# A change to a kernel

A Trainium2 kernel in raw Bass. Each change is traced through the code before it is run; then its result is given, and at the end why.

## The inputs

From the reference program:

~~~python
D_MODEL = 1024
BATCH = 1
SEQ = 512
DEPTH = 1
CHUNK = 64
EPS = 1e-6
NEG_INF = -1e30
CONV_CH = 512
CONV_K = 31
N_Q_HEADS = 8
N_KV_HEADS = 2
HEAD_DIM = 64
Q_GROUP = N_Q_HEADS // N_KV_HEADS
ATTN_WIDTH = N_Q_HEADS * HEAD_DIM
KV_WIDTH = N_KV_HEADS * HEAD_DIM
WINDOW = 128
WINDOW_CHUNKS = WINDOW // CHUNK
BAND = WINDOW_CHUNKS * CHUNK
N_BRANCH = 2
OFF_CONV = 0
OFF_Q = OFF_CONV + 2 * CONV_CH
OFF_K = OFF_Q + ATTN_WIDTH
OFF_V = OFF_K + KV_WIDTH
OFF_GATE = OFF_V + KV_WIDTH
IN_COLS = OFF_GATE + N_BRANCH * D_MODEL
PEER_HEADS = 8
PEER_NKEYS = 128
PEER_N = PEER_NKEYS * PEER_NKEYS
PEER_QDIM = 256
PEER_HALF = PEER_QDIM // 2
PEER_TOPK = 16
PEER_BLOCK = 128
N_MOD = 6
kernel_name = "hybrid_conv_swa_peer_block"
_drawn_inputs = setup_inputs
def setup_inputs(seed: int = 0) -> dict:
    key = jax.random.key(seed)
    ks = jax.random.split(key, 24)
    f32 = jnp.float32
    nrm = lambda k, shape, sc: jax.random.normal(k, shape, f32) * sc
    return {
        "x": nrm(ks[0], (BATCH, SEQ, D_MODEL), 1.0),
        "c": nrm(ks[1], (BATCH, D_MODEL), 1.0),
        "w_ada": nrm(ks[2], (DEPTH, D_MODEL, N_MOD * D_MODEL), D_MODEL ** -0.5),
        "b_ada": nrm(ks[3], (DEPTH, N_MOD * D_MODEL), 0.02),
        "g_norm1": 1.0 + nrm(ks[4], (DEPTH, D_MODEL), 0.02),
        "w_in": nrm(ks[5], (DEPTH, D_MODEL, IN_COLS), D_MODEL ** -0.5),
        "w_dw": nrm(ks[6], (DEPTH, CONV_K, CONV_CH), CONV_K ** -0.5),
        "b_dw": nrm(ks[7], (DEPTH, CONV_CH), 0.02),
        "ln_g": 1.0 + nrm(ks[8], (DEPTH, CONV_CH), 0.02),
        "ln_b": nrm(ks[9], (DEPTH, CONV_CH), 0.02),
        "w_conv_out": nrm(ks[10], (DEPTH, CONV_CH, D_MODEL), CONV_CH ** -0.5),
        "w_attn_out": nrm(ks[11], (DEPTH, ATTN_WIDTH, D_MODEL), ATTN_WIDTH ** -0.5),
        "attn_sinks": nrm(ks[12], (DEPTH, N_Q_HEADS), 0.5),
        "w_out": nrm(ks[13], (DEPTH, D_MODEL, D_MODEL), D_MODEL ** -0.5),
        "g_norm2": 1.0 + nrm(ks[14], (DEPTH, D_MODEL), 0.02),
        "w_pq": nrm(ks[15], (DEPTH, D_MODEL, PEER_HEADS * PEER_QDIM), D_MODEL ** -0.5),
        "sub_keys": nrm(ks[16], (DEPTH, PEER_HEADS, 2, PEER_NKEYS, PEER_HALF), PEER_HALF ** -0.5),
        "peer_u": nrm(ks[17], (DEPTH, PEER_N, D_MODEL), D_MODEL ** -0.5),
        "peer_v": nrm(ks[18], (DEPTH, PEER_N, D_MODEL), PEER_TOPK ** -0.5),
        "g_final": 1.0 + nrm(ks[19], (D_MODEL,), 0.02),
    }
def setup_inputs(seed=0):
    import zlib
    import numpy as np
    out = dict(_drawn_inputs(seed))
    spreads = {}
    factors = {'b_ada': 2.745,
     'g_norm1': 5.462,
     'b_dw': 6.081,
     'ln_g': 27.589,
     'ln_b': 27.118,
     'attn_sinks': 8.0,
     'g_norm2': 16.569,
     'g_final': 7.839}
    for name, (base, spread) in spreads.items():
        noise = np.random.default_rng([zlib.crc32(name.encode()), seed]).standard_normal(out[name].shape)
        drawn = base * np.exp(spread * noise) if base else spread * noise
        out[name] = jnp.asarray(drawn.astype(out[name].dtype))
    for name, factor in factors.items():
        out[name] = (out[name] * factor).astype(out[name].dtype)
    return out
~~~

## The kernel

This version passes the check below. Parts that the changes do not touch are left out, as marked.

~~~python
import math
import numpy as np
import concourse.bass as bass
from concourse import mybir
from contextlib import ExitStack
P = 128
D = 1024
T = 512
KT = D // P
TB = T // P
CT = 4
TAPS = 31
HEADS = 8
# ... lines 14 to 16 left out
PH = 8
NK = 128
# ... lines 19 to 21 left out
DOTS = 8
# ... lines 23 to 25 left out
DT = DB * P
XT = NK
HT = 32
PIECES = DT // HT
PRING = 2
EVERY = 4
EARLY = XT // EVERY
GAP = 11
GROUPS = DT // 4
BODY = 16
LATE = BODY - BODY // EVERY
TURNS = XT // BODY
# ... lines 38 to 49 left out
N_PROJ = N_LN + 2
N_WOUT = N_PROJ + KT
N_RMS2 = N_WOUT + KT
# ... lines 53 to 55 left out
def build(nc, stream, wada, skT, xT, cols, rows, biasd, identd, puT, pu, pv, gmat, hsave, out):
    f32, f32r, i32, u32 = mybir.dt.float32, mybir.dt.float32r, mybir.dt.int32, mybir.dt.uint32
    ALU, ACT, AX = mybir.AluOpType, mybir.ActivationFunctionType, mybir.AxisListType
    NEG = -3.0e38
    with ExitStack() as ctx:
        def sb(name, shape, dt=f32):
            return ctx.enter_context(nc.sbuf_tensor(name, shape, dt))
        def sem(name):
            return ctx.enter_context(nc.semaphore(name))
# ... lines 65 to 77 left out
        hT = big[:, 8 * D:12 * D].rearrange("p (k t) -> p k t", k=KT)
# ... lines 79 to 87 left out
        ones = sb("ones", [P, P])
# ... lines 89 to 93 left out
        std, rstd = stats[:, 0:T], stats[:, T:2 * T]
# ... lines 95 to 105 left out
        sq = att[:, 6 * T:8 * T].rearrange("p (a t) -> p a t", a=2)
# ... lines 107 to 151 left out
        def ada_count(i):
            return 16 * SLOT[:i + 1].count(SLOT[i])
# ... lines 154 to 161 left out
        w_dw = colv[:, 76:76 + CT * TAPS].rearrange("p (m k) -> p m k", m=CT)
        ccol = colv[:, 200:208]
        gfin = rowv[:, HEADS:HEADS + D]
        Q = mid[:, :]
        qh = Q[:, 0:4 * T].rearrange("p (e s t) -> p e s t", e=2, s=2)
        sc = Q[:, 4 * T:4 * T + 2 * 8 * NK].rearrange("p (e r n) -> p e r n", e=2, r=8)
        o1 = 4 * T + 2 * 8 * NK
        sc2 = Q[:, o1:o1 + 8 * NK].rearrange("p (r n) -> p r n", r=8)
# ... lines 170 to 172 left out
        A4 = attnT[:, :, :].rearrange("p m (b h k) -> p m b h k", h=PH, k=TOPK)
        bests, gw, isel, jsel = (A4[:, q] for q in range(4))
        eight = lambda o: att[:, o:o + TB * 2 * TOPK]
        vals, vidx = (eight(o).rearrange("p (b s k) -> p b s k", b=TB, s=2) for o in (0, 128))
# ... lines 177 to 180 left out
        vidx, pos, seg, low4, sh, mask, c15 = (a.bitcast(u32) for a in (vidx, pos, seg, low4, sh, mask, c15))
        diag = sq[:, :, :].rearrange("p a (q c) -> p (a q) c", c=P)
# ... lines 183 to 186 left out
        piece = big[:, 2 * D:10 * D].rearrange("p (a i t) -> p a i t", a=PRING, i=NK)
# ... lines 188 to 195 left out
        graw = att[:, 0:8 * DT].rearrange("p (s h a t) -> p s h a t", s=2, h=PIECES, a=4)
# ... lines 197 to 217 left out
        rden_ready = sem("rden_ready")
        consts = sem("consts")
        cond_ready = sem("cond_ready")
        tile_done = sem("tile_done")
        bank_free = [sem(f"bank_free{b}") for b in range(BANKS)]
# ... lines 223 to 228 stand in the diff
        gates_ready = sem("gates_ready")
        s_done, s_biased = sem("s_done"), sem("s_biased")
        nmx_ready, exp_done, p_ready = sem("nmx_ready"), sem("exp_done"), sem("p_ready")
        pt_done, pt_ready = sem("pt_done"), sem("pt_ready")
        o_done, o_ready = sem("o_done"), sem("o_ready")
        dve_step = sem("dve_step")
        dve_turn = sem("dve_turn")
# ... lines 236 to 240 left out
        sc_done, sc_ready, sc_free = sem("sc_done"), sem("sc_ready"), sem("sc_free")
# ... lines 242 to 247 left out
        piece_out = [sem(f"piece_out{k}") for k in range(PRING)]
# ... lines 249 to 262 left out
        def rest_after(n):
            return (n - GAP) * GROUPS // (EARLY + 1 - GAP) + 1
        def freed(eng, n):
            eng.wait_ge(bank_free[n % BANKS], n // BANKS + 1)
        block = ctx.enter_context(nc.Block())
        @block.sync
        def _(sp):
            sp.dma_start(colv[:, :], cols).then_inc(small_here, 16)
            def load_pair(p):
                if p >= P_WOUT:
                    sp.wait_ge(pair_begun, p + 2)
                elif p >= 4:
                    sp.wait_ge(pair_begun, p - 2)
                sp.dma_start(wring[:, p % 4, :, :, :].rearrange("p a b c -> p (a b c)"), stream[p, :, :]
                             ).then_inc(w_here[p % 4], 16)
            def load_ada(i):
                c = ada_before(i)
                if c in DIRECT:
                    sp.wait_ge(ada_eaten, DIRECT.index(c) + 1)
                elif c >= 0:
                    sp.wait_ge(ada_used, taken(c))
                sp.dma_start(ada_slot(i), wada[i, :, :]).then_inc(ada_here[SLOT[i]], 16)
            sp.dma_start(hT, xT).then_inc(x_here, 16)
            for i in range(2 * KT):
                load_ada(i)
                if i == 0:
                    sp.dma_start(ident[:, :], identd).then_inc(ident_here, 16)
# ... lines 290 to 300 left out
            sp.dma_start(rowv[:, :], rows).then_inc(late_here, 16)
            sp.wait_ge(ada_used, taken(3 * KT - 1))
            sp.dma_start(bias, biasd).then_inc(late_here, 16)
            for p in range(4, P_WOUT):
                load_pair(p)
            sp.wait_ge(s_done, TB * PAIRS)
# ... lines 307 to 318 left out
            sp.wait_ge(ada_used, taken(CHUNKS - 1))
            sp.dma_start(skw, skT).then_inc(skw_here, 16)
            for p in range(P_PQ, STREAM):
                load_pair(p)
            def load_u(n, e):
                sp.dma_start(uraw[:, e, :], puT[bass.ds(n, 1), :, :].rearrange("a p f -> (a p) f")
                             ).then_inc(u_here[e], 16)
            sp.wait_ge(pair_begun, STREAM - 2 + 4 + 1)
            for n in range(2):
                load_u(n, n)
            for n in range(2, GAP + 2):
                sp.wait_ge(ulo_gap, n - 1)
                load_u(n, n % 2)
            for p in range(GROUPS):
                for n in range(GAP, EARLY):
                    if rest_after(n) == p:
                        sp.wait_ge(ulo_early, n - GAP + 1)
                        load_u(n + 2, n % 2)
                if p % 8 == 7:
                    k = p // 8
                    sp.wait_ge(g_taken, p + 1 + 4)
                    sp.dma_start(gmat[k:k + 1, :, :].rearrange("a p f -> (a p) f"),
                                 piece[:, k % PRING, :, :].rearrange("p i t -> p (i t)")
                                 ).then_inc(piece_out[k % PRING], 16)
                if p == GROUPS - 5:
                    sp.wait_ge(piece_out[0], 16 * (PIECES // PRING))
                    sp.wait_ge(piece_out[1], 16 * (PIECES // PRING - 1))
                    for e in range(2):
                        sp.dma_start(vraw[:, e, :, :], pv[2 * e * P:(2 * e + 2) * P, :].rearrange("(a p) f -> p a f", p=P)
                                     ).then_inc(v_here[e], 16)
                    sp.dma_start(graw[:, 1, 0:PIECES - 1, :, :].rearrange("p h a t -> p h (a t)"),
                                 gmat[0:PIECES - 1, :, 0:4 * HT].rearrange("h p f -> p h f")).then_inc(g_here[1], 16)
            def load_v(g, e):
                sp.wait_ge(vlo_ready, g * BODY + 2 * e + 2)
                sp.dma_start(vraw[:, e % 2, :, :],
                             pv[bass.ds((g * BODY + 2 * e) * P, 2 * P), :].rearrange("(a p) f -> p a f", p=P)
                             ).then_inc(v_here[e % 2], 16)
            def load_g(g, q):
                sp.wait_ge(a_ready, g * BODY + 4 * q + 4)
                sp.dma_start(graw[:, (q + 1) % 2, :, :, :].rearrange("p h a t -> p h (a t)"),
                             gmat[:, :, bass.ds((g * BODY + 4 * q) * HT, 4 * HT)].rearrange("h p f -> p h f")
                             ).then_inc(g_here[(q + 1) % 2], 16)
# ... lines 361 to 366 stand in the diff
                        load_v(g, e)
                    for _ in range(1 if e % 2 else 2):
                        if not (last and i >= LATE - 2):
# ... lines 370 to 377 stand in the diff
                load_turn(g)
            for e in range(2):
                sp.wait_ge(h_saved[e], 16 * (TB + 1))
            sp.wait_ge(alo_ready, EVERY * (-(-4 * D // DT)) + 3)
            sp.dma_start(h_tok, hsave.rearrange("p (b d) -> p b d", b=TB)).then_inc(h_here, 16)
            load_turn(TURNS - 1, True)
            for b in range(TB):
                sp.wait_ge(y_out, b + 1)
                sp.dma_start(out[b * P:(b + 1) * P, :], yout[:, b, :]).then_inc(out_done, 16)
            sp.wait_ge(out_done, 16 * TB)
        @block.gpsimd
        def _(pool):
            nc.gpsimd.memset(ones[:, :], 1.0).then_inc(consts, 1)
# ... lines 391 to 393 left out
            nc.gpsimd.iota(iotan[:, :], pattern=[[1, NK]], base=0, channel_multiplier=0,
# ... lines 395 to 399 left out
            nc.gpsimd.sem_inc(sel_free, 1)
            STEPS = 9
            def select_half(h, e, half, done):
                n = [half * 5]
                def pstep(ins):
# ... lines 405 to 407 left out
                    nc.gpsimd.sem_inc(pool_turn, 1)
# ... lines 409 to 412 left out
                for w in (8, 4, 2):
                    pstep(nc.gpsimd.tensor_tensor(x[:, :, :, 0:w], x[:, :, :, 0:w], x[:, :, :, w:2 * w],
                                                  ALU.add))
                i = nc.gpsimd.tensor_tensor(dst[:, :, bass.ds(h, 1), :].rearrange("p b a k -> p b (a k)"),
                                            x[:, :, :, 0], x[:, :, :, 1], ALU.add)
# ... lines 418 to 425 left out
            def rest_gap(n):
                pool.wait_ge(uhi_ready, n + 1)
                nc.gpsimd.sem_inc(pool_turn, 1)
                nc.gpsimd.tensor_tensor(Us[:, n % 2, 1, :], uraw[:, n % 2, :], Us[:, n % 2, 0, :].bitcast(f32),
                                        ALU.subtract).then_inc(ulo_gap, 1)
            with pool.Fori(0, PH // 2 - 2) as h2:
                for e in range(2):
                    select(h2 * 2 + e, e, h2 * (2 * STEPS) + e * STEPS)
            select(PH - 4, 0, (PH - 4) * STEPS)
            rest_gap(0)
            rest_gap(1)
            pool.wait_ge(pos_ready, PH - 2)
            select_half(PH - 3, 1, 0, (PH - 3) * STEPS)
            rest_gap(2)
            select_half(PH - 3, 1, 1, (PH - 3) * STEPS)
            for n in range(3, 5):
                rest_gap(n)
            pool.wait_ge(pos_ready, PH - 1)
            select_half(PH - 2, 0, 0, (PH - 2) * STEPS)
            rest_gap(5)
            select_half(PH - 2, 0, 1, (PH - 2) * STEPS)
            for n in range(6, GAP):
                rest_gap(n)
            def fetch(table, it, r0, first=False):
                for half in range(2):
                    if not first or half:
                        pool.wait_ge(row_used, it * (2 * DOTS) + (r0 + half * DOTS - ROWBUF + 1))
                    nc.gpsimd.tensor_copy(islot[:, half, :], eidx[:, bass.ds(it * (2 * DOTS) + half * DOTS, DOTS)]
                                          ).then_inc(slot_copied, 1)
                    pool.wait_ge(slot_copied, it * 2 + (r0 // DOTS + half + 1))
                    nc.gpsimd.sem_inc(pool_turn, 1)
                    for s in range(DOTS):
                        r = half * DOTS + s
                        if s and not (first and r < ROWBUF):
                            pool.wait_ge(row_used, it * (2 * DOTS) + (r0 + r - ROWBUF + 1))
                            nc.gpsimd.sem_inc(pool_turn, 1)
# ... lines 462 to 466 left out
            for k in range(PRING):
                pool.wait_ge(piece_out[k], 16 * (PIECES // PRING))
# ... lines 469 to 475 left out
        def _(pe):
            def bank(n):
                if n >= BANKS:
                    pe.wait_ge(bank_free[n % BANKS], n // BANKS)
                return ps[:, n % BANKS, :]
            def column_sum(o, sq0, k, count):
                pe.wait_ge(sq_ready, sq0 + k + 1)
                mm = nc.tensor.matmul(o, ones[:, :], sq[:, (sq0 + k) % 2, :], start=(k == 0), stop=(k == count - 1))
                mm.then_inc(sq_used if k < count - 1 else tile_done, 1)
            def column_sums(n, sq0, count):
                o = bank(n)
                for k in range(count):
                    column_sum(o, sq0, k, count)
# ... lines 489 to 533 left out
            for k in range(KT):
                pe.wait_ge(n1lo_ready, k + 1)
                for j in range(2):
                    mm = three(pair[j], j, k, begins=(j == 0 and k == 0))
                    if k == KT - 1:
                        mm.then_inc(tile_done, 1)
            for j in range(2, 2 * P_GATE):
                mm = front_tile(bank(N_CONV + j), j)
                mm.then_inc(tile_done, 1)
# ... lines 543 to 601 left out
            def attn_projection(d):
# ... lines 603 to 610 left out
                mm = product(ps[:, 4 + d % 4, :], lambda k: wring[:, p % 4, d % 2, CT + k, :], lambda k: attnT[:, k, :], CT,
# ... lines 612 to 614 left out
            o = bank(N_LN)
            pe.wait_ge(y_ready, CT)
            mm = product(o, lambda k: ones[:, :], lambda k: y[:, k, :], CT)
            mm.then_inc(tile_done, 1)
            attn_projection(1)
            attn_projection(2)
            column_sums(N_LN + 1, KT, CT)
            for d in range(3, KT):
                attn_projection(d)
            for d in range(KT):
                p = P_PROJ + d // 2
                if d == 0:
                    pe.wait_ge(silu_ready, CT)
                mm = product(bank(N_PROJ + d), lambda k: wring[:, p % 4, d % 2, k, :], lambda k: y[:, k, :], CT,
                             begins=(d % 2 == 0))
                mm.then_inc(tile_done, 1)
            for d in range(KT):
                pe.wait_ge(wout_lo, d + 1)
                o = bank(N_WOUT + d)
                for k in range(KT):
                    if d == 0:
                        pe.wait_ge(merged_lo, k + 1)
                    hi, lo = (wparts[:, d % 2, w, k * P:(k + 1) * P] for w in range(2))
                    for a, b in ((hi, 0), (hi, 1), (lo, 0)):
                        mm = nc.tensor.matmul(o, a, mparts[:, b, k, :], start=(k == 0 and a is hi and b == 0),
                                              stop=(k == KT - 1 and a is lo))
# ... lines 641 to 649 stand in the diff
                for q in range(4):
                    mm = nc.tensor.transpose(ps[:, 6 + i % 2, q * P:(q + 1) * P],
                                             src[:, 4 * half + q, b * P:(b + 1) * P], ident[:, :])
                mm.then_inc(side_done, 1)
            for r in range(2):
                for s in range(4):
                    p = P_PQ + 4 * r + s
                    pe.wait_ge(w_here[p % 4], w_count(p))
                    for j in range(2):
# ... lines 659 to 662 left out
                        mm.then_inc(tile_done, 1)
                        if r == s == j == 0:
                            modulation(5).then_inc(mod_done, 1)
                    if r == s == 0:
                        pe.wait_ge(mod_ready, 5)
                        for half in range(2):
                            for q in range(4):
                                mm = nc.tensor.matmul(ps[:, 6 + half, q * P:(q + 1) * P], ones[:, :],
# ... lines 671 to 674 left out
                    pe.wait_ge(sc_ready, r * 4 + s + 1)
# ... lines 676 to 686 left out
                    transposed(2 + w, hT, w // 2, w % 2)
            for half in range(2):
                transposed(2 + 2 * TB + half, nT, 0, half)
            def hidden(n, e, early=False):
                if not early:
                    pe.wait_ge(ulo_ready, n - (EARLY - 1))
                elif n < GAP:
                    pe.wait_ge(ulo_gap, n + 1)
                else:
                    pe.wait_ge(ulo_early, n - GAP + 1)
                pe.wait_ge(gel_ready, n + 1)
                for k in range(KT):
                    hi, lo = (Us[:, e, w, k * P:(k + 1) * P] for w in range(2))
                    for a, b in ((hi, 0), (hi, 1), (lo, 0)):
                        mm = nc.tensor.matmul(ps[:, 6 + e, 0:DT], a, xs[:, b, k, :],
                                              start=(k == 0 and a is hi and b == 0), stop=(k == KT - 1 and a is lo))
# ... lines 703 to 705 left out
            for n in range(GAP - 1):
                hidden(n, n % 2, True)
            pe.wait_ge(list_in, 1)
            for q, src in enumerate((isel, jsel, gw)):
                o = bank(N_LIST + q)
# ... lines 711 to 713 left out
                mm.then_inc(tile_done, 1)
            hidden(GAP - 1, (GAP - 1) % 2, True)
            for q in range(3):
                freed(pe, N_LIST + q)
            nc.tensor.sem_inc(oh_used, 12)
# ... lines 719 to 740 left out
            def dense_turn(g, last=False, first=False):
                for d in range(BODY):
                    nxt = d + 1
                    if nxt % EVERY != EVERY - 1 and not (last and nxt == BODY):
                        i = nxt - nxt // EVERY
                        hidden(g * LATE + (EARLY + i), i % 2)
                    output(g * BODY + d, d % 2, last and d == BODY - 1, first and d == 0)
# ... lines 748 to 754 left out
        def _(act):
# ... lines 756 to 758 left out
            def squares(src, n0, used, count, need):
                for k in range(count):
                    need(k)
                    if k >= 2:
                        act.wait_ge(sq_used, used + k - 1)
                    f(sq[:, (n0 + k) % 2, :], src(k), ACT.Square).then_inc(sq_ready, 1)
            def root(n, count):
                act.wait_ge(tile_done, n + 1)
# ... lines 767 to 777 left out
            def w_round(j):
                p = j // 2
                act.wait_ge(w_here[p % 4], w_count(p))
                if HIS <= j < 2 * P_GATE + HIS:
                    act.wait_ge(tile_done, N_CONV + j - HIS + 1)
# ... lines 783 to 796 left out
            for j in range(2 * P_GATE):
                n = N_CONV + j
                act.wait_ge(tile_done, n + 1)
                if j < 2 * CT:
                    if j % 2:
                        m = j // 2
                        if m >= 2:
                            freed(act, n - 5)
                        f(sg[:, m % 2, :], ps[:, n % BANKS, :], ACT.Sigmoid).then_inc(bank_free[n % BANKS], 1)
                else:
                    c = j - 2 * CT
# ... lines 808 to 810 left out
                    if c == 0:
                        act.wait_ge(bank_free[n % BANKS], n // BANKS + 1)
                        nc.scalar.sem_inc(vt_ready, 1)
# ... lines 814 to 861 left out
            squares(lambda k: y[:, k, :], KT, KT - 1, CT, lambda k: act.wait_ge(yc_ready, k + 1))
            root(N_LN + 1, CT * P)
            for m in range(CT):
# ... lines 865 to 868 left out
            def wout_round(d):
                p = P_WOUT + d // 2
                act.wait_ge(w_here[p % 4], w_count(p))
                if d >= 2:
                    act.wait_ge(tile_done, N_WOUT + d - 1)
                f(wparts[:, d % 2, 0, :], wring[:, p % 4, d % 2, :, :].rearrange("p k c -> p (k c)"), ACT.Copy
                  ).then_inc(wout_hi, 1)
            for k in range(KT):
                if k == 4:
                    wout_round(0)
# ... lines 879 to 887 stand in the diff
            for k in range(KT):
                act.wait_ge(n_ready, k + 1)
                f(xs[:, 0, k, :], nT[:, k, P:T], ACT.Copy).then_inc(xhi_ready, 1)
            for half in range(2):
                act.wait_ge(side_done, half + 1)
                f(g2row[:, half * T:(half + 1) * T], ps[:, 6 + half, :], ACT.Copy).then_inc(side_free, 1)
            nc.scalar.sem_inc(sc_ready, 1)
            nc.scalar.sem_inc(sc_free, 2)
            for e in range(2):
                nc.scalar.sem_inc(h_saved[e], 16)
# ... lines 898 to 901 left out
            def two_heads(h2, last=False):
                h = h2 * 2
                for e in range(2):
                    if last:
                        round_u(e, e, 0)
                    for half in range(2):
                        n0 = N_PQ + 2 * e + half
                        act.wait_ge(tile_done, h * 2 + n0 + 1)
# ... lines 910 to 912 left out
                    for c in range(2):
                        i = f(sc[:, e, 4 * c:4 * c + 4, :].rearrange("p r n -> p (r n)"), ps[:, 4 + c, :], ACT.Copy)
                    i.then_inc(sc_ready, 1)
# ... lines 916 to 920 left out
            with act.Fori(0, PH // 2 - 1) as h2:
                two_heads(h2)
            act.wait_ge(xlo_ready, KT)
            nc.scalar.sem_inc(u_done, 2)
            nc.scalar.sem_inc(gel_ready, 2)
            two_heads(PH // 2 - 1, True)
            for half in range(2):
                act.wait_ge(side_done, 3 + 2 * TB + half)
                act.wait_ge(h_saved[half], 16 * (TB + 1))
                f(n_tok[:, half * T:(half + 1) * T], ps[:, 6 + half, :], ACT.Copy).then_inc(side_free, 1)
            def gelu_early(n):
# ... lines 932 to 938 stand in the diff
                    for q in (0, 2):
                        i = N_LIST + q
                        act.wait_ge(tile_done, i + 1)
                        f(lists[:, q, :], ps[:, i % BANKS, 0:DT], ACT.Copy).then_inc(bank_free[i % BANKS], 1)
                gelu_early(n)
                round_u(n + 2, n % 2, (n + 2) // 2)
            nc.scalar.sem_inc(g_taken, 4)
            for i in range(GROUPS):
                c, k = i % 4, i // 8
                if i % 8 == 0 and k >= PRING:
                    act.wait_ge(piece_out[k % PRING], 16 * (k // PRING))
                act.wait_ge(oh_used, i + 1 + 12)
                f(piece[:, k % PRING, :, i % 8 * 4:i % 8 * 4 + 4].rearrange("p i t -> p t i"),
                  ps[:, c, :].rearrange("p (t i) -> p t i", t=4), ACT.Copy).then_inc(g_taken, 1)
                for n in range(GAP, EARLY):
                    if rest_after(n) == i:
                        gelu_early(n)
                        if n >= GAP + 1:
                            round_u(n + 1, (n + 1) % 2, (n + 1) // 2)
            act.wait_ge(g_taken, GROUPS + 4)
            f(graw[:, 1, PIECES - 1, :, :], piece[:, (PIECES - 1) % PRING, 0:4, :], ACT.Copy).then_inc(g_last, 1)
            nc.scalar.sem_inc(ulo_ready, 1)
            nc.scalar.sem_inc(alo_ready, 3)
            nc.scalar.sem_inc(v_done, 2)
            nc.scalar.sem_inc(vlo_ready, 4)
            nc.scalar.sem_inc(a_ready, 8)
            def deviation(b):
                act.wait_ge(y_sum, b + 1)
                f(acc[:, 1, :], yout[:, b, :], ACT.Square, accum_out=ssum[:, b:b + 1]).then_inc(y_sq, 1)
                act.wait_ge(y_sq, b + 1)
                f(sstd[:, b:b + 1], ssum[:, b:b + 1], ACT.Sqrt, bias=eps[:, 0:1], scale=1.0 / D).then_inc(y_std, 1)
            def dense_turn(g, last=False):
                for d in range(BODY):
                    o = g * BODY + d
                    nxt = d + 1
                    if nxt % EVERY != EVERY - 1 and not (last and nxt == BODY):
                        i = nxt - nxt // EVERY
                        round_u(g * LATE + (EARLY + i), i % 2, g * (LATE // 2) + (EARLY + i) // 2)
                    if d % EVERY != EVERY - 1:
                        i = d - d // EVERY
                        act.wait_ge(u_done, g * LATE + (EARLY + i + 1 + 2))
                        before = 3 if d % EVERY < 2 else 2
                        act.wait_ge(alo_ready, o + (1 + 3 - before))
                        f(gel[:, i % 2, :], ps[:, 6 + i % 2, 0:DT], ACT.Gelu).then_inc(gel_ready, 1)
                    act.wait_ge(v_here[d // 2 % 2], g * (BODY * 4) + (d // 4 + 1) * 16)
                    act.wait_ge(v_done, o + 1)
                    f(Vs[:, d % 2, 0, :], vraw[:, d // 2 % 2, d % 2, :], ACT.Copy).then_inc(vhi_ready, 1)
                    if last and d == BODY - 2:
                        deviation(0)
            with act.Fori(0, TURNS // 2) as g:
                dense_turn(g)
            act.wait_ge(dots_ready, SLOTS // DOTS)
            f(act_w[:, :], dots[:, :], ACT.Gelu).then_inc(gelu_ready, 1)
            with act.Fori(TURNS // 2, TURNS - 1) as g:
                dense_turn(g)
            dense_turn(TURNS - 1, True)
# ... lines 995 to 997 left out
        def _(dve):
            v = nc.vector
            count = [0]
            def step(ins):
                count[0] += 1
                ins.then_inc(dve_step, 1)
            def settled():
                dve.wait_ge(dve_step, count[0])
            def scale_rows(stage, between=None):
                n = N_RMS2 if stage else N_RMS1
                freed(dve, n)
                step(v.reciprocal(rstd, std))
                settled()
                for k in range(KT):
                    if stage and k == 0:
                        dve.wait_ge(gate_done, 2 * KT)
                    v.tensor_tensor(nT[:, k, :], hT[:, k, :], rstd, ALU.mult).then_inc(scaled, 1)
# ... lines 1015 to 1018 left out
            def chunk(i):
# ... lines 1020 to 1028 left out
                else:
                    op.then_inc(macc_ready, 1)
                    dve.wait_ge(macc_ready, q + 1)
                    v.sem_inc(ada_used, 1)
# ... lines 1033 to 1035 left out
            def n1_rest(k, at):
                dve.wait_ge(dve_step, at)
# ... lines 1038 to 1043 left out
            def glu(m):
                n = N_CONV + 2 * m
                dve.wait_ge(tile_done, n + 1)
# ... lines 1047 to 1050 left out
            def taps(count):
                for _ in range(count):
# ... lines 1053 to 1062 left out
                    else:
                        dve.wait_ge(dve_step, tap_end[m])
# ... lines 1065 to 1076 left out
            def first_coefficients():
# ... lines 1078 to 1080 left out
                v.scalar_tensor_tensor(coef[:, 0, :], mod[:, KT:2 * KT], 1.0, g1, ALU.add, ALU.mult).then_inc(mod_ready, 1)
# ... lines 1082 to 1113 left out
            for a in range(TB * PAIRS):
# ... lines 1115 to 1123 left out
                v.tensor_tensor(ssb[:, a % 2, :, c0:KEYS], S[:, :, c0:KEYS], bias[:, 2 * m:2 * m + 2, c0:KEYS],
                                ALU.add).then_inc(s_biased, 1)
                dve.wait_ge(s_biased, a + 1)
                step(v.tensor_reduce(mx[:, a % 2, :], ssb[:, a % 2, :, c0:KEYS], axis=AX.X, op=ALU.max))
# ... lines 1128 to 1133 left out
                step(v.tensor_tensor(den[:, a % 2, :], rs[:, a % 2, :], es[:, a % 2, :], ALU.add))
# ... lines 1135 to 1138 left out
            taps(CT * TAPS)
# ... lines 1140 to 1146 left out
            dve.wait_ge(y_ready, CT)
            dve.wait_ge(tile_done, N_LN + 1)
            v.tensor_scalar(rstd, ps[:, N_LN % BANKS, :], 1.0 / (CT * P), None, ALU.mult
                            ).then_inc(bank_free[N_LN % BANKS], 1)
            freed(dve, N_LN)
            for m in range(CT):
# ... lines 1153 to 1156 left out
            freed(dve, N_LN + 1)
            step(v.reciprocal(rstd, std))
            settled()
            dve.wait_ge(yc_ready, CT)
            for m in range(CT):
# ... lines 1162 to 1175 left out
            for d in range(KT):
# ... lines 1177 to 1179 left out
                dve.wait_ge(tile_done, n + 1)
# ... lines 1181 to 1183 left out
                freed(dve, n)
                v.tensor_tensor(gates[:, d, :], gates[:, d, :], gates[:, KT + d, :], ALU.add).then_inc(merged, 1)
                if d >= 1:
                    merged_rest(d - 1)
                if d == 5:
                    wout_rest(0)
                    wout_rest(1)
# ... lines 1191 to 1196 stand in the diff
                dve.wait_ge(tile_done, n + 1)
                v.scalar_tensor_tensor(hT[:, d, :], ps[:, n % BANKS, :], mod[:, 2 * KT + d:2 * KT + d + 1], hT[:, d, :],
                                       ALU.mult, ALU.add).then_inc(bank_free[n % BANKS], 1)
                if d + 2 < KT:
                    wout_rest(d + 2)
# ... lines 1202 to 1207 stand in the diff
                if k == 2:
                    dve.wait_ge(mod_done, 3)
                    take_mod(MOD3, 3 * KT, 5 * KT).then_inc(mod_ready, 1)
                    dve.wait_ge(mod_ready, 3)
                    v.scalar_tensor_tensor(coef[:, 1, :], mod[:, 4 * KT:5 * KT], 1.0, g2, ALU.add, ALU.mult
# ... lines 1213 to 1215 left out
            step(take_mod(MOD3, 5 * KT, 6 * KT))
            settled()
            for k in range(KT):
                i = v.tensor_scalar(diag[:, k, :], ident[:, :], mod[:, 5 * KT + k:5 * KT + k + 1], None, ALU.mult)
            i.then_inc(mod_ready, 1)
            step(v.memset(c15, 15))
            base = count[0]
            per = [0]
# ... lines 1224 to 1231 stand in the diff
                dve.wait_ge(sel_free, h + 1)
                for half in range(2):
                    i = v.tensor_tensor(hot[:, half].rearrange("p b k a -> p (b k) a"),
                                        posa[:, half].rearrange("p b k -> p (b k)").unsqueeze(2)
                                        .broadcast_to([P, TB * TOPK, TOPK]),
# ... lines 1237 to 1269 stand in the diff
                        hstep(v.tensor_tensor(
# ... lines 1271 to 1310 stand in the diff
            dve.wait_ge(pos_ready, PH)
            for half in range(2):
                step(v.tensor_tensor(hot[:, half], hot[:, half], vidf[1][:, :, half, :].unsqueeze(2)
                                     .broadcast_to([P, TB, TOPK, TOPK]), ALU.mult))
            settled()
            for half, dst in enumerate((isel, jsel)):
                step(v.tensor_reduce(dst[:, :, PH - 1, :], hot[:, half], axis=AX.X, op=ALU.add))
            dve.wait_ge(sm_exp, 1)
            gv = gw.rearrange("p b h k -> p (b h) k")
            step(v.tensor_reduce(gsum[:, :], gv, axis=AX.X, op=ALU.add))
            settled()
            step(v.reciprocal(gsum[:, :], gsum[:, :]))
            settled()
            dve.wait_ge(sel_free, PH)
            v.tensor_tensor(gv, gv, gsum[:, :].unsqueeze(2).broadcast_to([P, TB * PH, TOPK]), ALU.mult
                            ).then_inc(list_in, 1)
            v.scalar_tensor_tensor(eidx[:, :], isel[:, 0, :, :].rearrange("p h k -> p (h k)"), float(NK),
                                   jsel[:, 0, :, :].rearrange("p h k -> p (h k)"), ALU.mult, ALU.add
                                   ).then_inc(idx_ready, 1)
            dve.wait_ge(tile_done, N_LIST + 2)
            v.tensor_copy(lists[:, 1, :], ps[:, (N_LIST + 1) % BANKS, 0:DT]).then_inc(bank_free[(N_LIST + 1) % BANKS], 1)
            for q in range(3):
                freed(dve, N_LIST + q)
# ... lines 1334 to 1337 left out
            for i in range(GROUPS):
# ... lines 1339 to 1347 left out
                for n in range(GAP, EARLY):
# ... lines 1349 to 1356 left out
            def weigh(g, d):
                o, a = g * BODY + d, d % 2
                if d % EVERY == EVERY - 1:
                    act_t = early[:, bass.ds(g * (BODY // EVERY) + d // EVERY, 1), :].rearrange("p a t -> p (a t)")
# ... lines 1361 to 1365 left out
                ga = act_t.rearrange("p (h t) -> p h t", h=PIECES)
# ... lines 1367 to 1369 left out
                v.sem_inc(dve_turn, 1)
# ... lines 1371 to 1377 left out
            def dot(g, s):
                dve.wait_ge(row_here[s % ROWBUF], g * (16 * DOTS // ROWBUF) + (s // ROWBUF + 1) * 16)
                v.tensor_tensor_reduce(out=row[:, s % ROWBUF, :], in0=row[:, s % ROWBUF, :], in1=n_tok, scale=1.0, scalar=0.0,
                                       op0=ALU.mult, op1=ALU.add, accum_out=dot1[:, s:s + 1]).then_inc(row_used, 1)
            def dots_out(g):
                dve.wait_ge(row_used, g * DOTS + DOTS)
                v.tensor_copy(dots[:, bass.ds(g * DOTS, DOTS)], dot1[:, :]).then_inc(dots_ready, 1)
                dve.wait_ge(dots_ready, g + 1)
            def add_row(g, s):
                half = TURNS // 2
# ... lines 1388 to 1390 left out
                v.scalar_tensor_tensor(acc[:, s % 2, :], row[:, s % ROWBUF, :],
                                       act_w[:, bass.ds(g * ADDS + (s - half * ADDS), 1)],
                                       acc[:, s % 2, :], ALU.mult, ALU.add).then_inc(row_used, 1)
            def residual(b):
# ... lines 1395 to 1399 left out
                step(v.tensor_tensor(yout[:, b, :], src, g2row, ALU.mult))
                settled()
                v.tensor_tensor(yout[:, b, :], yout[:, b, :], h_tok[:, b, :], ALU.add).then_inc(y_sum, 1)
            def norm(b):
                dve.wait_ge(y_std, b + 1)
                step(v.reciprocal(srstd[:, b:b + 1], sstd[:, b:b + 1]))
# ... lines 1406 to 1419 stand in the diff
                            dots_out(g * 4 + d // 4)
                    elif not last:
                        for s in range(ADDS * d // BODY, ADDS * (d + 1) // BODY):
                            add_row(g, s)
                    else:
                        left = SLOTS - ADDS * (TURNS // 2 - 1)
                        for s in range(2 * d, min(2 * d + 2, left)):
                            add_row(g, s)
                        if d == BODY - 5:
                            dve.wait_ge(row_used, 2 * SLOTS)
                            step(v.tensor_tensor(acc[:, 0, :], acc[:, 0, :], acc[:, 1, :], ALU.add))
                            dve.wait_ge(h_here, 16)
                        if d == BODY - 4:
# ... lines 1433 to 1439 stand in the diff
            dve.wait_ge(gelu_ready, 1)
            step(v.tensor_tensor(act_w[:, :], act_w[:, :], gw[:, 0, :, :].rearrange("p h k -> p (h k)"), ALU.mult))
            settled()
            with dve.Fori(TURNS // 2, TURNS - 1) as g:
                dense_turn(g, add_row)
            dense_turn(TURNS - 1, add_row, True)
# ... lines 1446 to 1462 left out
def kernel(x, c, w_ada, b_ada, g_norm1, w_in, w_dw, b_dw, ln_g, ln_b, w_conv_out, w_attn_out, attn_sinks, w_out,
# ... lines 1464 to 1467 left out
    A = np.asarray
# ... lines 1469 to 1478 left out
    cols = np.concatenate([col(b_ada), col(g_norm1), col(g_norm2), col(b_dw), col(ln_g), col(ln_b),
                           A(w_dw)[0].T.reshape(CT, P, TAPS).transpose(1, 0, 2).reshape(P, -1), col(c)], 1)
    rows = np.broadcast_to(np.concatenate([A(attn_sinks)[0][pair], A(g_final)])[None], (P, HEADS + D))
    hidden_order = ([n for n in range(XT) if n % EVERY == EVERY - 1] + [n for n in range(XT) if n % EVERY != EVERY - 1])
    arrays = {
        "stream": stream, "wada": A(w_ada)[0].reshape(KT, P, MODS, D).transpose(2, 0, 1, 3).reshape(MODS * KT, P, D),
        "skT": A(sub_keys)[0].reshape(2 * PH, NK, P).transpose(2, 0, 1),
        "xT": A(x)[0].T.reshape(KT, P, T).transpose(1, 0, 2),
        "cols": cols, "rows": rows, "biasd": slope_bias(), "identd": np.eye(P, dtype=np.float32),
# ... lines 1488 to 1494 left out
    gmat = nc.dram_tensor("gmat", (PIECES, P, NK * HT), _mybir.dt.float32, kind="Internal").ap()
# ... lines 1496 to 1499 left out
~~~

## The check

Each version is built for the chip and then run in the instruction-level simulator with its race detector on. The run must end, and the outputs must be finite and agree with the reference within bounds. A version can fail by a data race, a semaphore race, a deadlock, NaN or inf, wrong values, a read of memory that it has not written, or a refusal by the build. The simulator fills memory that was never written with NaN and refuses most reads of bytes that still belong to an earlier tile.

## Change 1, to the kernel above

~~~diff
--- before.py
+++ after.py
@@ -223,6 +223,7 @@
         mod_done = sem("mod_done")
         mod_ready = sem("mod_ready")
         sq_ready, sq_used = sem("sq_ready"), sem("sq_used")
+        sum_ready = sem("sum_ready")
         scaled = sem("scaled")
         n_ready = sem("n_ready")
         gate_done, gate_taken = sem("gate_done"), sem("gate_taken")
@@ -361,6 +362,9 @@
             def load_turn(g, last=False, first=False):
                 i = 0
                 for e in range(BODY // 2):
+                    if first and e == 2:
+                        for k in range(PRING):
+                            sp.wait_ge(piece_out[k], 16 * (PIECES // PRING))
                     if e % 2 == 0 and not (first and e == 0):
                         load_g(g, e // 2)
                     if not (first and e < 2):
@@ -370,8 +374,6 @@
                             sp.wait_ge(ulo_ready, g * LATE + i + 1)
                             load_u(g * LATE + (EARLY + 2 + i), i % 2)
                         i += 1
-            for k in range(PRING):
-                sp.wait_ge(piece_out[k], 16 * (PIECES // PRING))
             sp.wait_ge(ulo_early, EARLY - GAP + 1)
             load_turn(0, first=True)
             with sp.Fori(1, TURNS - 1) as g:
@@ -641,9 +643,10 @@
                         if d % 2 == 0 and k == 0 and a is hi and b == 0:
                             mm.then_inc(pair_begun, 1)
                 mm.then_inc(tile_done, 1)
-            column_sums(N_RMS2, KT + CT, KT)
             pe.wait_ge(attn_merged, KT)
             modulation(3)
+            pe.wait_ge(sum_ready, KT - 1)
+            nc.tensor.matmul(bank(N_RMS2), ones[:, :], std, start=True, stop=True).then_inc(tile_done, 1)
             modulation(4).then_inc(mod_done, 1)
             def transposed(i, src, b, half):
                 pe.wait_ge(side_free, i - 1)
@@ -879,9 +882,16 @@
                     wout_round(1)
                 act.wait_ge(merged, k + 1)
                 f(mparts[:, 0, k, :], gates[:, k, :], ACT.Copy).then_inc(merged_hi, 1)
+            def square(k):
+                freed(act, N_WOUT + k)
+                if k >= 2:
+                    act.wait_ge(sum_ready, max(k - 2, 1))
+                f(sq[:, k % 2, :], hT[:, k, :], ACT.Square).then_inc(sq_ready, 1)
             for d in range(2, KT):
                 wout_round(d)
-            squares(lambda k: hT[:, k, :], KT + CT, KT + CT - 2, KT, lambda k: freed(act, N_WOUT + k))
+                square(d - 2)
+            for k in range(KT - 2, KT):
+                square(k)
             root(N_RMS2, D)
             act.wait_ge(mod_ready, 4)
             modulate()
@@ -932,7 +942,7 @@
                 act.wait_ge(u_done, n + 1 + 2)
                 f(early[:, n, :], ps[:, 6 + n % 2, 0:DT], ACT.Gelu).then_inc(gel_ready, 1)
             for n in range(GAP):
-                if n == GAP - 2:
+                if n == GAP - 4:
                     act.wait_ge(sm_in, 1)
                     f(gw[:, :, :, :], gw[:, :, :, :], ACT.Exp).then_inc(sm_exp, 1)
                 if n == GAP - 1:
@@ -1191,6 +1201,11 @@
                 if d < 6:
                     chunk(4 * KT + d)
             merged_rest(KT - 1)
+            def sum_square(k):
+                dve.wait_ge(sq_ready, KT + CT + k + 1)
+                if k > 1:
+                    dve.wait_ge(sum_ready, k - 1)
+                v.tensor_tensor(std, sq[:, 0, :] if k == 1 else std, sq[:, k % 2, :], ALU.add).then_inc(sum_ready, 1)
             dve.wait_ge(mod_ready, 2)
             for d in range(KT):
                 n = N_WOUT + d
@@ -1202,6 +1217,9 @@
                 if d < 5:
                     chunk(5 * KT - 2 + 2 * d)
                     chunk(5 * KT - 2 + 2 * d + 1)
+                if d >= 2:
+                    sum_square(d - 1)
+            sum_square(KT - 1)
             for k in range(4, KT):
                 freed(dve, N_WOUT + k)
             def second_coefficients(k):
@@ -1224,8 +1242,8 @@
             def hstep(ins, h):
                 per[0] += 1
                 ins.then_inc(dve_step, 1)
-            def hsettled(h, e, k):
-                dve.wait_ge(dve_step, h * k + base + per[0])
+            def hsettled(h, lag=0):
+                dve.wait_ge(dve_step, h * STEPS + base + (per[0] - lag))
                 v.sem_inc(dve_turn, 1)
             STEPS = 72
             def one_hot(h):
@@ -1237,33 +1255,32 @@
                                         iotan[:, 1 - half:1 - half + TOPK].unsqueeze(1)
                                         .broadcast_to([P, TB * TOPK, TOPK]), ALU.is_equal)
                 i.then_inc(pos_ready, 1)
+            ROWS = [(b, half) for b in range(TB) for half in range(2)]
+            def first_max(e, i):
+                b, half = ROWS[i]
+                return v.max(vals[:, b, half, 0:8], sc[:, e, i, :])
             def two_heads(h2, last=False):
                 h = h2 * 2
                 per[0] = 0
                 for e in range(2):
-                    start = per[0]
-                    dve.wait_ge(sc_ready, h + e + 2)
-                    v.sem_inc(dve_turn, 1)
-                    for b in range(TB):
-                        for half in range(2):
-                            hstep(v.max(vals[:, b, half, 0:8], sc[:, e, 2 * b + half, :]), h)
-                    hsettled(h, e, STEPS)
-                    for b in range(TB):
-                        for half in range(2):
-                            hstep(v.match_replace(out=sc2[:, 2 * b + half, :], in_to_replace=vals[:, b, half, 0:8],
-                                                  in_values=sc[:, e, 2 * b + half, :], imm_value=NEG), h)
-                            hstep(v.max_index(out=vidx[:, b, half, 0:8], in_max=vals[:, b, half, 0:8],
-                                              in_values=sc[:, e, 2 * b + half, :]), h)
-                    hsettled(h, e, STEPS)
-                    for b in range(TB):
-                        for half in range(2):
-                            hstep(v.max(vals[:, b, half, 8:16], sc2[:, 2 * b + half, :]), h)
-                    hsettled(h, e, STEPS)
-                    for b in range(TB):
-                        for half in range(2):
-                            i = v.max_index(out=vidx[:, b, half, 8:16], in_max=vals[:, b, half, 8:16],
-                                            in_values=sc2[:, 2 * b + half, :])
-                            hstep(i, h)
+                    final = last and e == 1
+                    hsettled(h)
+                    for i, (b, half) in enumerate(ROWS):
+                        hstep(v.match_replace(out=sc2[:, i, :], in_to_replace=vals[:, b, half, 0:8],
+                                              in_values=sc[:, e, i, :], imm_value=NEG), h)
+                        hstep(v.max_index(out=vidx[:, b, half, 0:8], in_max=vals[:, b, half, 0:8],
+                                          in_values=sc[:, e, i, :]), h)
+                    hsettled(h, 8)
+                    for i, (b, half) in enumerate(ROWS):
+                        if i == 4:
+                            hsettled(h, 4)
+                        hstep(v.max(vals[:, b, half, 8:16], sc2[:, i, :]), h)
+                    hsettled(h, 4)
+                    for i, (b, half) in enumerate(ROWS):
+                        if i == 4:
+                            hsettled(h, 4)
+                        hstep(v.max_index(out=vidx[:, b, half, 8:16], in_max=vals[:, b, half, 8:16],
+                                          in_values=sc2[:, i, :]), h)
                     for s in range(5):
                         na, nb = min(1 << s, TOPK - (1 << s) + 1), TOPK >> s
                         a0 = (1 << s) - 1
@@ -1271,40 +1288,60 @@
                             cand[:, :, 16 * s:16 * s + na * nb].rearrange("p t (a b) -> p t a b", a=na),
                             vals[:, :, 0, a0:a0 + na].unsqueeze(3).broadcast_to([P, TB, na, nb]),
                             vals[:, :, 1, 0:nb].unsqueeze(2).broadcast_to([P, TB, na, nb]), ALU.add), h)
-                    hsettled(h, e, STEPS)
+                    hsettled(h, 5)
                     v.tensor_copy(vidf[e], vidx).then_inc(sc_free, 1)
+                    hsettled(h)
                     for b in range(TB):
                         hstep(v.max(best[:, b, 0:8], cand[:, b, :]), h)
-                    hsettled(h, e, STEPS)
+                    hsettled(h, 2)
                     for b in range(TB):
+                        if b == 2:
+                            hsettled(h, 4)
                         hstep(v.match_replace(out=cand2[:, b, :], in_to_replace=best[:, b, 0:8],
                                               in_values=cand[:, b, :], imm_value=NEG), h)
                         hstep(v.max_index(out=pos[:, b, 0:8], in_max=best[:, b, 0:8], in_values=cand[:, b, :]), h)
-                    hsettled(h, e, STEPS)
+                    hsettled(h, 4)
                     for b in range(TB):
+                        if b == 2:
+                            hsettled(h, 2)
                         hstep(v.max(best[:, b, 8:16], cand2[:, b, :]), h)
-                    hsettled(h, e, STEPS)
+                    hsettled(h, 2)
                     for b in range(TB):
+                        if b == 2:
+                            hsettled(h, 2)
                         hstep(v.max_index(out=pos[:, b, 8:16], in_max=best[:, b, 8:16], in_values=cand2[:, b, :]), h)
                     hstep(v.tensor_copy(bests[:, :, bass.ds(h + e, 1), :].rearrange("p b a k -> p b (a k)"),
                                         best[:, :, :]), h)
-                    hsettled(h, e, STEPS)
+                    def ahead(i0, i1):
+                        if not final:
+                            for i in range(i0, i1):
+                                hstep(first_max((e + 1) % 2, i), h)
+                            return i1 - i0
+                        return 0
+                    if not final:
+                        dve.wait_ge(sc_ready, h + e + 3)
+                        v.sem_inc(dve_turn, 1)
+                    hsettled(h, 1)
                     hstep(v.tensor_scalar(seg, pos, 4, None, ALU.logical_shift_right), h)
                     hstep(v.tensor_scalar(low4, pos, 15, 16, ALU.bitwise_and, ALU.bitwise_or), h)
-                    hsettled(h, e, STEPS)
+                    hsettled(h, ahead(0, 2))
                     hstep(v.tensor_scalar(sh, seg, -1.0, 4.0, ALU.mult, ALU.add), h)
                     hstep(v.tensor_tensor(mask, c15, seg, ALU.logical_shift_right), h)
-                    hsettled(h, e, STEPS)
+                    hsettled(h, ahead(2, 4))
                     hstep(v.tensor_tensor(posa[:, 0], low4, sh, ALU.logical_shift_right), h)
                     hstep(v.tensor_tensor(posa[:, 1], pos, mask, ALU.bitwise_and), h)
-                    hsettled(h, e, STEPS)
-                    if not (last and e == 1):
+                    hsettled(h, ahead(4, 8))
+                    if not final:
                         one_hot(h + e)
-                assert per[0] == 2 * STEPS, per
+                assert per[0] == 2 * STEPS - 8 * last, per
+            dve.wait_ge(sc_ready, 2)
+            for i in range(8):
+                step(first_max(0, i))
+            base = count[0]
             with dve.Fori(0, PH // 2 - 1) as h2:
                 two_heads(h2)
             two_heads(PH // 2 - 1, True)
-            count[0] = base + PH * STEPS
+            count[0] = base + PH * STEPS - 8
             v.tensor_tensor(gw, bests, bests[:, :, :, 0:1].broadcast_to([P, TB, PH, TOPK]), ALU.subtract
                             ).then_inc(sm_in, 1)
             one_hot(PH - 1)
@@ -1406,14 +1443,19 @@
                 settled()
                 v.scalar_tensor_tensor(yout[:, b, :], yout[:, b, :], srstd[:, b:b + 1], gfin, ALU.mult, ALU.mult
                                        ).then_inc(y_out, 1)
-            def dense_turn(g, rows, last=False):
+            def dense_turn(g, rows, last=False, first=False):
                 for d in range(BODY):
                     nxt = d + 1
                     if nxt % EVERY != EVERY - 1 and not (last and nxt == BODY):
                         i = nxt - nxt // EVERY
                         rest_u(g * LATE + (EARLY + i), i % 2)
                     weigh(g, d)
-                    if rows is dot:
+                    if first:
+                        for s in range(4 * DOTS * max(d - 2, 0) // (BODY - 2), 4 * DOTS * max(d - 1, 0) // (BODY - 2)):
+                            dot(s // DOTS, s % DOTS)
+                            if s % DOTS == DOTS - 1:
+                                dots_out(s // DOTS)
+                    elif rows is dot:
                         for s in (2 * (d % 4), 2 * (d % 4) + 1):
                             dot(g * 4 + d // 4, s)
                         if d % 4 == 3:
@@ -1433,7 +1475,8 @@
                             residual(0)
                         if d == BODY - 2:
                             norm(0)
-            with dve.Fori(0, TURNS // 2) as g:
+            dense_turn(0, dot, first=True)
+            with dve.Fori(1, TURNS // 2) as g:
                 dense_turn(g, dot)
             step(v.memset(acc[:, 0, :], 0.0))
             step(v.memset(acc[:, 1, :], 0.0))
~~~

### Trace

1. The hunks in order.
- Semaphore `sum_ready` is added.
- SP: the two `piece_out` waits move from before turn 0 into `load_turn(first)` at `e == 2`.
- PE: `column_sums(N_RMS2, ...)` becomes one matmul of `ones` with `std`, placed after `modulation(3)`.
- ACT: the last squares are interleaved with `wout_round`, over `sq[:, k % 2]`, waiting on `sum_ready`.
- ACT: the Exp over `gw` moves from n=9 to n=7 (`GAP - 4`).
- DVE: `sum_square` adds squares into `std`.
- DVE: `hsettled` gets a lag, the first maxima of a head run inside the previous head, and the `dve_step` totals change.
- DVE: turn 0 is unrolled, with dots spread over d=2..15.

2. SP wait. Can anything before `e == 2` touch unfinished pieces? In turn 0, `load_g` is skipped at e=0 and `load_v` at e=0,1. Only `load_u` runs there, into `uraw`, which was already filled while pieces were in flight. `load_g(0, 1)` reads all of `gmat` at e=2, after both waits for 16*8. The last piece store is issued at p=127 of the earlier SP loop, so the wait can be met. Pool keeps its own `piece_out` waits before its rows.

3. `sum_square` values. Calls are k=1..6 at d=2..7, then k=7, so `sum_ready` ends at 7, which is the PE's `sum_ready, KT - 1`. k=1 waits `sq_ready` for KT+CT+2, the second square of this stage, and computes `sq[0] + sq[1]`. k=2 waits for KT+CT+3 and `sum_ready` 1, then adds `sq[0]`. k=7 adds `sq[1]` after `sum_ready` 6. All eight squares enter once, and the ones matmul sums partitions, so the value is the same sum.

4. Overwriting of `sq`. Square 2 overwrites `sq[0]` after `sum_ready` 1, which consumed both halves. Square 3 overwrites `sq[1]`, also after 1. Square 4 waits 2, the sum that read square 2; square 7 waits 5, the sum that read square 5. Squares 0 and 1 follow `root(N_LN + 1)` on ACT, whose `tile_done` wait covers the earlier PE reads of `sq`. Each square waits for its `hT` write through `freed(act, N_WOUT + k)`.

5. Is there a cycle in W_OUT? ACT order is round 2, square 0, round 3, square 1, round 4, square 2. DVE at d=2 needs round 4 for `wout_rest(4)`, then squares 0 and 1 for `sum_square(1)`; both precede square 2 on ACT. At d=3, round 5 follows square 2, which needs `sum_ready` 1 from d=2. In the middle, d=5 needs round 7, which follows square 4, which needs `sum_ready` 2 from d=3. Square 7 needs 5, given at d=6. No cycle.

6. `std` as an operand. The last DVE reader, `reciprocal(rstd, std)`, is settled long before. The matmul is fp32 with a 512-column result in one bank, and its operands are SBUF. `root(N_RMS2, D)` rewrites `std` only after `tile_done` reaches N_RMS2+1, which this matmul gives. `diag`, an alias of `sq`, is written after stage-1 `scale_rows` waits for that root. Could `sq` written earlier hit `wparts` or `mparts` in `att`? The old square 0 needed only tile 5 done and could run under tile 7, so those buffers cannot lie under `sq`. Other uses of `stats` are in lines left out.

7. PE reordering. `modulation(3)` still follows `attn_merged` and still precedes `modulation(4)`, which carries the `mod_done` increment. Its chunks, below 32, precede the DVE's W_OUT loop. DVE waits for `mod_done` 3 only after issuing every sum, so the matmul cannot be blocked by it. `bank(N_RMS2)` keeps its free wait.

8. Step counts. A non-final head has 16+8+8+5+4+8+4+4+1+2+2+2+8 = 72 steps, and the final one 64. Eight maxima precede the new `base`. At h=6 the end value is 432+136 = 568 = 8*72-8, matching the assert and `count[0]`.

9. Lags, first part. At head start `hsettled(h)` covers all eight first maxima. After 16 ops, lag 8 covers replace and index for rows 0-3; the second maxima of rows 0-3 follow. At i=4, four more are issued with lag 4, so all 16 are done. After the eight maxima, lag 4 covers rows 0-3, and at i=4 lag 4 covers all eight. The candidates read complete `vals`. Lag 5 then covers every `max_index` before `vidf` is copied and `sc_free` rises. A full `hsettled(h)` covers the candidates.

10. Lags, second part. Four `best` maxima with lag 2 give b=0,1; at b=2, lag 4 gives all four. Eight ops with lag 4 give b=0,1; at b=2, lag 2 gives all eight. Four upper maxima go the same way. Before `seg`, lag 1 excludes only the `bests` copy, so `pos` is complete. `ahead` issues its ops first and returns their number, so lags 2, 2 and 4 cover `seg`/`low4`, `sh`/`mask` and `posa`. In the final head the lag is 0, which covers `bests` before `gw`.

11. Do the early maxima clobber `vals`? They write `vals[..., 0:8]` after the candidates have settled, and nothing in the tail reads `vals`. They read `sc[(e + 1) % 2]` for head h+e+1. With the preset 1, head k gives `sc_ready` k+2, so the wait h+e+3 is exact; head 0 waits 2. ACT may refill that slot only after that head's own `vidf` copy.

12. DVE now waits for head k+1's scores before `one_hot(k)`. ACT's head k+1 has the slot free through head k-1's copy. Pool's `select` of head 5 stands behind `rest_gap(1)`, which needs `round_u(1)`, issued by ACT after head 6's scores. So scores of head 6 cannot depend on `one_hot(5)`. `xlo_ready` is needed before head 6; if Pool gives it within selects up to 4, those need only `one_hot(4)`, already issued. The lines giving `xlo_ready` and `h_saved` are left out.

13. Exp at n=7. `sm_in` needs `one_hot(6)`, hence the select of head 5, hence `rest_gap(2)` and `uhi_ready` 3, given by `round_u(2)` at n=0. Nothing from n>=7 is needed, and `gw` is ordered by `sm_in`.

14. Turn 0. The bounds are 32*max(d-2,0)//14 to 32*max(d-1,0)//14: d=2 gives 0..1, d=3 gives 2..3, d=8 gives 13..15, d=15 gives 29..31. All 32 dots run once, in order, with `dots_out` at 7, 15, 23 and 31. `Fori(1, 4)` supplies the other 12 groups for 16. An integer `g` already serves the last turn.

15. The riskiest new access is the next head's `first_max` writing `vals` inside the current head. It closes by the full `hsettled(h)` after the `vidf` copy and by `dve.wait_ge(sc_ready, h + e + 3)`. The traced counts, slots and waits agree; residual doubt rests on aliases of `stats` and waits in omitted lines. The forecast is that the version passes.

Verdict before the run: it passes the check (chance of passing: 85 in 100).

### Result

The version passed the check. It also gave the right result on a Trainium2 chip.

## Why change 1 passed

A near version deadlocked:

~~~text
DeadlockException: Deadlock detected!
simulate(): machine quiescent with 16 timeline(s) still parked — deadlock:
  core 0 I-182: parked on SemWait { wait: SyncWait { sync_type: semaphore, id: 127, ant_name: Some("ada_used"), wait_mode: sem_ge_imm, wait_value: Some(40), wait_reg: None }, receive_overhead_ns: 0 }
  core 0 I-2566: parked on SemWait { wait: SyncWait { sync_type: semaphore, id: 167, ant_name: Some("wout_lo"), wait_mode: sem_ge_imm, wait_value: Some(5), wait_reg: None }, receive_overhead_ns: 12 }
[cut]
~~~

From that version to this one:

~~~diff
--- before.py
+++ after.py
@@ -883,11 +883,14 @@
                 act.wait_ge(merged, k + 1)
                 f(mparts[:, 0, k, :], gates[:, k, :], ACT.Copy).then_inc(merged_hi, 1)
-            for d in range(2, KT):
-                wout_round(d)
-            for k in range(KT):
+            def square(k):
                 freed(act, N_WOUT + k)
                 if k >= 2:
                     act.wait_ge(sum_ready, max(k - 2, 1))
                 f(sq[:, k % 2, :], hT[:, k, :], ACT.Square).then_inc(sq_ready, 1)
+            for d in range(2, KT):
+                wout_round(d)
+                square(d - 2)
+            for k in range(KT - 2, KT):
+                square(k)
             root(N_RMS2, D)
             act.wait_ge(mod_ready, 4)
@@ -1210,6 +1213,4 @@
                 v.scalar_tensor_tensor(hT[:, d, :], ps[:, n % BANKS, :], mod[:, 2 * KT + d:2 * KT + d + 1], hT[:, d, :],
                                        ALU.mult, ALU.add).then_inc(bank_free[n % BANKS], 1)
-                if d >= 2:
-                    sum_square(d - 1)
                 if d + 2 < KT:
                     wout_rest(d + 2)
@@ -1217,4 +1218,6 @@
                     chunk(5 * KT - 2 + 2 * d)
                     chunk(5 * KT - 2 + 2 * d + 1)
+                if d >= 2:
+                    sum_square(d - 1)
             sum_square(KT - 1)
             for k in range(4, KT):
~~~

The place most likely to break is the loop ACT → DVE → PE → ACT during W_OUT. In the near version ACT runs rounds 2 to 7 before any square. Its round 6 waits for `N_WOUT + 5`, so tile 4 must be finished. PE's tile 4 waits for `wout_lo` 5, which `wout_rest(4)` supplies. DVE reaches that call at d=2 only after `sum_square(1)`, whose wait for `sq_ready` needs squares 0 and 1, both queued behind round 7. The message shows the PE leg, parked on `wout_lo` 5. The wait on `ada_used` 40 is likely downstream of the stopped DVE.

In this version `square(d - 2)` follows each `wout_round(d)`, so squares 0 and 1 stand before round 4. Square 2 needs the freed bank of W_OUT tile 2 and `sum_ready` 1, both given at d=2. `sum_square(d - 1)` also moved behind `wout_rest(d + 2)`, so PE gets its weights first. By the code, the ACT interleaving is what opens the cycle: with the DVE move alone, `sum_square(1)` would still wait behind round 7, which needs tile 5 and hence `wout_rest(5)` at d=3 (not run). The deciding rule comes from the code: each engine's waits are met in its program order, so an increment behind a wait cannot help to satisfy it.

The trace in hindsight. The forecast was right. Step 5 decided it, following ACT, DVE and the rounds to "No cycle"; its counts recount correctly.

Step 2 is false in "after both waits for 16*8" and "issued at p=127". `xs[:, 0, k, :]` takes `nT[:, k, P:T]`, 384 columns, so with DT = 384 there are 12 pieces and 96 groups: the waits are for 16*6 = 96 and the last store is at p=95. Its "reads all of `gmat`" is also too wide: `load_g(0, 1)` reads `4 * HT` columns of every piece. The order it argues still stands, since every piece is touched.

Step 6 rested on left-out aliases of `stats` and `att`, step 12 on the unseen giver of `xlo_ready`. The pass settles these for the simulator, and the chip run gave the right result.

To carry over. When a reduction moves from PE to DVE and its inputs come from ACT, trace the ACT, DVE and PE queues together. Check that no producer of an input stands behind a wait that the consumer's later work must release.
